# A change to a kernel

A Trainium2 kernel in Tile for eight cores. Each change is traced through the code before it is run; then its result is given, and at the end why.

## The inputs

From the reference program:

~~~python
D_MODEL = 1024
BATCH = 1
SEQ = 512
DEPTH = 2
N_META = 16
GRID_W = 64
N_HEADS = 8
N_KV_HEADS = 2
HEAD_DIM = 128
GQA_GROUP = N_HEADS // N_KV_HEADS
ATTN_WIDTH = N_HEADS * HEAD_DIM
KV_WIDTH = N_KV_HEADS * HEAD_DIM
ROT_HALF = HEAD_DIM // 2
ROPE_THETA = 10000.0
Q_BLOCK = 128
F_GROUPS = 4
F_GROUP_DIM = 128
F_WIDTH = F_GROUPS * F_GROUP_DIM
N_BRANCH = 2
IN_WIDTH = 2 * F_WIDTH + 2 * ATTN_WIDTH + 2 * KV_WIDTH + N_BRANCH * D_MODEL
EPS = 1e-6
kernel_name = "hybrid_fnet_axialgqa_gated_encoder"
_drawn_inputs = setup_float32
def setup_float32(seed: int = 0) -> dict:
    key = jax.random.key(0)
    ks = jax.random.split(key, 12)
    f32 = jnp.float32
    x = jax.random.normal(ks[0], (BATCH, SEQ, D_MODEL), f32)
    meta_tokens = jax.random.normal(ks[1], (N_META, D_MODEL), f32)
    norm_g = 1.0 + 0.02 * jax.random.normal(ks[2], (DEPTH, D_MODEL), f32)
    w_in = jax.random.normal(ks[3], (DEPTH, D_MODEL, IN_WIDTH), f32) * D_MODEL ** -0.5
    b_gate = 0.02 * jax.random.normal(ks[4], (DEPTH, N_BRANCH * D_MODEL), f32)
    q_norm_g = 1.0 + 0.02 * jax.random.normal(ks[5], (DEPTH, HEAD_DIM), f32)
    k_norm_g = 1.0 + 0.02 * jax.random.normal(ks[6], (DEPTH, HEAD_DIM), f32)
    w_fmix = jax.random.normal(ks[7], (DEPTH, F_GROUPS, F_GROUP_DIM, F_GROUP_DIM), f32) * F_GROUP_DIM ** -0.5
    w_fproj = jax.random.normal(ks[8], (DEPTH, F_WIDTH, D_MODEL), f32) * F_WIDTH ** -0.5
    w_aproj = jax.random.normal(ks[9], (DEPTH, ATTN_WIDTH, D_MODEL), f32) * ATTN_WIDTH ** -0.5
    w_out = jax.random.normal(ks[10], (DEPTH, D_MODEL, D_MODEL), f32) * D_MODEL ** -0.5
    return {"x": x, "meta_tokens": meta_tokens, "norm_g": norm_g, "w_in": w_in, "b_gate": b_gate,
            "q_norm_g": q_norm_g, "k_norm_g": k_norm_g, "w_fmix": w_fmix, "w_fproj": w_fproj,
            "w_aproj": w_aproj, "w_out": w_out}
def setup_float32(seed=0):
    import zlib
    import numpy as np
    out = dict(_drawn_inputs(seed))
    spreads = {}
    factors = {'norm_g': 5.81, 'b_gate': 8.0, 'q_norm_g': 8.0, 'k_norm_g': 8.0}
    for name, (base, spread) in spreads.items():
        noise = np.random.default_rng([zlib.crc32(name.encode()), seed]).standard_normal(out[name].shape)
        drawn = base * np.exp(spread * noise) if base else spread * noise
        out[name] = __import__('jax').numpy.asarray(drawn.astype(out[name].dtype))
    for name, factor in factors.items():
        out[name] = (out[name] * factor).astype(out[name].dtype)
    return out
def setup_inputs():
    return {k: jnp.asarray(v).astype(jnp.bfloat16) for k, v in setup_float32(0).items()}
~~~

## The kernel

This version passes the check below.

~~~python
import numpy as np
from concourse import mybir
import concourse.bass as bass
AF = mybir.ActivationFunctionType
ALU = mybir.AluOpType
AX = mybir.AxisListType
fp16 = mybir.dt.float16
bf16 = mybir.dt.bfloat16
f32 = mybir.dt.float32
NC = 8
T = 66
S = 528
SH = 265
KD = 8
EPS = 1e-6
GROUPS = [list(range(8))]
def input_shard_spec():
    eight = ("core_a", "core_b", "hbm")
    return {"x": (None, eight, None), "meta_tokens": (eight, None)}
def _positions():
    ref = np.zeros((NC, T), np.int64)
    for r in range(NC):
        ref[r, :64] = 16 + 64 * r + np.arange(64)
        ref[r, 64:] = 2 * r + np.arange(2)
    return ref
def _constants():
    ref = _positions()
    flat = ref.reshape(-1)
    tok = flat - 16
    row = np.where(tok >= 0, tok // 64, 0).astype(np.float64)
    col = np.where(tok >= 0, tok % 64, 0).astype(np.float64)
    inv = 10000.0 ** (-np.arange(0, 64, 2) / 64.0)
    ang = np.zeros((128, S))
    for d in range(128):
        ang[d] = (row if d < 64 else col) * inv[d % 32]
    full = np.stack([np.cos(ang), np.sin(ang)], axis=1).astype(np.float32)
    own = np.ascontiguousarray(full.reshape(128, 2, NC, T).transpose(0, 2, 1, 3))
    rot = np.zeros((128, 128), np.float16)
    for d in range(128):
        if d % 64 < 32:
            rot[d + 32, d] = -1.0
        else:
            rot[d - 32, d] = 1.0
    order = np.concatenate([ref[:, :64].reshape(-1), ref[:, 64:].reshape(-1)])
    where = {int(v): i for i, v in enumerate(flat)}
    rows = np.array([where[int(v)] for v in order])
    ph = 2 * np.pi * ((flat[:, None] * np.arange(SH)[None, :]) % S) / S
    cm = (np.cos(ph) / np.sqrt(S))[rows].astype(np.float16)
    sm = (np.sin(ph) / np.sqrt(S))[rows].astype(np.float16)
    dd = np.arange(128)
    phd = 2 * np.pi * ((dd[:, None] * dd[None, :]) % 128) / 128
    sc = 0.5 / np.sqrt(128)
    csd = np.zeros((128, 2, 128), np.float16)
    for h in range(2):
        csd[:, h, :64] = np.cos(phd)[:, 64 * h:64 * h + 64] * sc
        csd[:, h, 64:] = -np.sin(phd)[:, 64 * h:64 * h + 64] * sc
    eye = np.eye(128, dtype=np.float16)
    eye_bf = (np.eye(128, dtype=np.uint16) * 0x3F80).view(np.float16)
    pack = np.concatenate([eye_bf, eye, rot, csd.reshape(128, 256)], axis=1)
    return pack, full.astype(np.float16), own, cm, sm
def kernel(tc, ins, outs):
    nc = tc.nc
    x, meta = ins["x"], ins["meta_tokens"]
    w_in, out = ins["w_in"], outs[0]
    pack_n, full_n, own_n, cm_n, sm_n = _constants()
    pack_d, full_d, own_d = nc.inline_tensor(pack_n, name="pack_c"), nc.inline_tensor(full_n, name="rope_c"), nc.inline_tensor(own_n, name="ropeown_c")
    cm_d, sm_d = nc.inline_tensor(cm_n, name="cm_c"), nc.inline_tensor(sm_n, name="sm_c")
    i32 = mybir.dt.int32
    from contextlib import ExitStack
    with ExitStack() as es:
        wp = es.enter_context(tc.sbuf_pool(name="weights", bufs=1))
        sb = es.enter_context(tc.sbuf_pool(name="work", bufs=1))
        pt_pool = es.enter_context(tc.sbuf_pool(name="prob", bufs=2))
        ps2 = es.enter_context(tc.psum_pool(name="ps2", bufs=2))
        ps1 = es.enter_context(tc.psum_pool(name="ps1", bufs=4))
        def big():
            return ps2.tile([128, 2, 512], f32, name="big")
        def small(shape, dt=f32):
            return ps1.tile(shape, dt, name="small")
        def after(inst, earlier):
            tc.add_manual_dep(inst.ins, earlier.ins.name, mybir.DependencyInfo(mybir.DependencyClass.Sync, mybir.DependencyReason.DATA), reason="order of transfers")
        def queued(inst, earlier):
            tc.add_manual_dep(inst.ins, earlier.ins.name, mybir.DependencyInfo(mybir.DependencyClass.NoSync, mybir.DependencyReason.DATA), reason="issue order")
        issued = []
        gate = []
        def dma(out, in_, kb, window=1024):
            d = nc.sync.dma_start(out=out, in_=in_)
            if gate:
                after(d, gate.pop())
                del issued[:-1]
                issued[0] = (issued[0][0], 0)
            room = window - kb
            for e, sz in reversed(issued):
                room -= sz
                if room < 0:
                    after(d, e)
                    break
            if issued:
                queued(d, issued[-1][0])
            issued.append((d, kb))
            return d
        pack = wp.tile([128, 640], fp16, name="pack")
        xo = sb.tile([T, 1024], bf16, name="xo")
        dma(xo[0:64, :], x[0], 0)
        nc.gpsimd.dma_start(out=xo[64:66, :], in_=meta[:, :])
        nc.scalar.dma_start(out=pack[:], in_=pack_d[:, :])
        vec = sb.tile([16, 128], bf16, name="vec")
        vec2 = sb.tile([8, 128], bf16, name="vec2")
        nc.scalar.dma_start(out=vec[0:16, :], in_=ins["norm_g"][:, :].rearrange("l (k p) -> (l k) p", p=128))
        one = sb.tile([128, 1], f32, name="one")
        nc.vector.memset(one[:], 0.0)
        tc.keep_in_program_order(nc.scalar.activation(one[:], one[:], AF.Sqrt))
        ropeo = wp.tile([128, 2, T], f32, name="ropeo")
        nc.gpsimd.dma_start(out=ropeo[:], in_=own_d[:, bass.ds(nc.gpsimd.partition_id(), 1)].rearrange("p o i t -> p (o i) t"))
        nc.scalar.dma_start(out=vec2[0:2, :], in_=ins["q_norm_g"][:, :])
        nc.scalar.dma_start(out=vec2[2:4, :], in_=ins["k_norm_g"][:, :])
        idb = pack[:, 0:128].bitcast(bf16)
        id16, rot = pack[:, 128:256], pack[:, 256:384]
        csd = pack[:, 384:640].rearrange("p (h c) -> p h c", h=2)
        W = [dict(), dict()]
        def load_cols(l, nm, start, n, step=256, tag=None, window=1024):
            t = wp.tile([128, KD, n], bf16, name=f"{nm}{l}", tag=tag or f"{nm}{l}")
            v = w_in[l][:, bass.ds(start, n)].rearrange("(k p) c -> p k c", p=128)
            st = min(KD, max(1, step * 4 // n))
            for a in range(0, KD, st):
                dma(t[:, a:a + st], v[:, a:a + st], st * n // 4, window)
            W[l][nm] = t
        def load_rows(l, nm, src, kt, tag=None):
            t = wp.tile([128, kt, 1024], bf16, name=f"{nm}{l}", tag=tag or f"{nm}{l}")
            v = src[l].rearrange("(k p) c -> p k c", p=128)
            for a in range(kt):
                dma(t[:, a:a + 1], v[:, a:a + 1], 256)
            W[l][nm] = t
        load_cols(0, "k", 2048, 256, window=9999)
        w_q0 = wp.tile([128, KD, 1024], bf16, name="q0", tag="aprojB")
        q0_v = w_in[0][:, 1024:2048].rearrange("(k p) c -> p k c", p=128)
        q0_loads = [dma(w_q0[:, :, 256 * a:256 * a + 256], q0_v[:, :, 256 * a:256 * a + 256], 512, 9999) for a in range(4)]
        pid = nc.sync.partition_id()
        load_cols(0, "fv", pid * 64, 64, window=9999)
        load_cols(0, "v", 2304, 256, window=9999)
        for ll in range(2):
            dma(vec2[4 + 2 * ll:6 + 2 * ll, :], ins["b_gate"][ll, bass.ds(pid * 256, 256)].rearrange("(b c) -> b c", c=128), 1)
        cm = wp.tile([128, 4, SH], fp16, name="cm")
        sm = wp.tile([128, 4, SH], fp16, name="sm")
        cm5 = wp.tile([128, SH], fp16, name="cm5")
        sm5 = wp.tile([128, SH], fp16, name="sm5")
        nc.gpsimd.memset(cm5[:], 0.0)
        nc.gpsimd.memset(sm5[:], 0.0)
        rope = wp.tile([128, 2, S], fp16, name="rope")
        def load_layer_a(l):
            if l == 1:
                load_cols(l, "k", 2048, 256)
                load_cols(l, "v", 2304, 256)
                load_cols(l, "q", pid * 128 + 1024, 128)
                dma(rope[:], full_d[:, :, :], 264)
            if l == 0:
                for t, t5, d in ((cm, cm5, cm_d), (sm, sm5, sm_d)):
                    dma(t[:], d[0:512, :].rearrange("(j p) s -> p j s", p=128), 265)
                    dma(t5[0:16, :], d[512:528, :], 8)
        def load_layer_a2(l):
            if l == 1:
                load_cols(l, "ag", pid * 128 + 2560, 128)
                load_cols(l, "fv", pid * 64, 64)
            load_cols(l, "gt", pid * 256 + 3584, 256)
            if l == 0:
                load_cols(l, "fg", 512, 512)
            t = wp.tile([128, 4, 128], bf16, name=f"fmix{l}")
            dma(t[:], ins["w_fmix"][l].rearrange("g c d -> c g d"), 128)
            W[l]["fmix"] = t
        def load_layer_b(l):
            if l == 1:
                load_cols(l, "fg", 512, 512)
            load_rows(l, "fproj", ins["w_fproj"], 4, tag="fproj")
            load_rows(l, "aproj", ins["w_aproj"], 8, tag="aproj" + "AB"[l])
            load_rows(l, "wout", ins["w_out"], 8, tag="wout")
        onesd = wp.tile([128, 128], bf16, name="onesd")
        nc.vector.memset(onesd[:], 1.0 / 128)
        onesf = wp.tile([128, 128], f32, name="onesf")
        nc.vector.memset(onesf[:], 1.0 / 128)
        onesn = wp.tile([128, 128], bf16, name="onesn")
        nc.vector.memset(onesn[:], 1.0 / 1024)
        mir = wp.tile([128, 1], f32, name="mir")
        nc.vector.memset(mir[0:64], 1.0)
        nc.vector.memset(mir[64:128], -1.0)
        epst = wp.tile([128, 1], f32, name="epst")
        nc.vector.memset(epst[:], EPS)
        def rsqrt(src, shape, nm, pool, bias=None, out=None):
            y = pool.tile(shape, f32, name=nm + "y")
            bias = epst[0:shape[0]] if bias is None else bias
            keep_sq["a"] = nc.scalar.activation(y[:], src, AF.Sqrt, bias=bias)
            z = y if out is None else out
            nc.vector.reciprocal(z[:], y[:])
            return z
        keep_sq = {}
        def table(func, behind):
            a = nc.scalar.activation(one[:], one[:], func)
            queued(a, behind)
            return a
        def exchange(dst, src, stream=None, behind=None, **kw):
            return exchange_n([(dst, src, kw)], stream, behind)
        def exchange_n(parts, stream=None, behind=None, later=()):
            dsts = [p[0] for p in parts] + [p[0] for p in later]
            with tc.collective(replica_groups=GROUPS, shared_outs=dsts, sems=2 if later else 1, stream=stream) as cc:
                sets = [(list(parts), cc.sems[0])] + ([(list(later), cc.sems[1])] if later else [])
                incs = []
                for some, sem in sets:
                    inc = 0
                    for i, (dst, src, kw) in enumerate(some):
                        inc += cc.remote_dma_broadcast_einops(dst, src, remote_sem=sem, **kw)
                        if i == 0 and behind is not None:
                            after(cc.last_trigger, behind)
                    incs.append(inc)
                for (some, sem), inc in zip(sets, incs):
                    cc.wait_inc(sem, inc, acquire=[p[0] for p in some])
                return cc.last_trigger
        ones1 = wp.tile([T, 128], f32, name="ones1")
        nc.vector.memset(ones1[:], 1.0)
        wrm = sb.tile([128, 512], bf16, name="wrm", tag="gsend")
        nc.vector.memset(wrm[:], 0.0)
        def keep_clock(n, cols=512):
            p = big()
            for _ in range(n):
                nc.tensor.matmul(p[:, 0, 0:cols], wrm[:, 0:128], wrm[:, 0:cols], start=True, stop=True)
        keep_clock(7)
        start = big()
        hp = start[:, 0].bitcast(bf16)[:, 0:KD * T].rearrange("p (k t) -> p k t", k=KD)
        vp = start[:, 0].bitcast(bf16)[:, 576:592]
        nc.tensor.transpose(vp, vec[:], idb[0:16, 0:16])
        vt = wp.tile([128, 16], f32, name="vt")
        nc.vector.tensor_copy(vt[:], vp)
        for k in range(KD):
            nc.tensor.transpose(hp[:, k, :], xo[:, k * 128:(k + 1) * 128], idb[0:T, 0:T])
        keep_clock(6, 256)
        rotf = wp.tile([128, 128], f32, name="rotf")
        nc.gpsimd.tensor_copy(rotf[:], rot)
        idf = wp.tile([128, 128], f32, name="idf")
        nc.gpsimd.tensor_copy(idf[:], id16)
        vp2 = start[:, 0].bitcast(bf16)[:, 600:604]
        nc.tensor.transpose(vp2, vec2[0:4, :], idb[0:4, 0:4])
        vt2 = wp.tile([128, 4], f32, name="vt2")
        nc.vector.tensor_copy(vt2[:], vp2)
        qg = wp.tile([128, 2], f32, name="qg")
        nc.vector.tensor_scalar(qg[:], vt2[:, 0:2], 128.0 ** -0.5, None, ALU.mult)
        kg = vt2[:, 2:4]
        kcs = wp.tile([128, 2, 2, T], f32, name="kcs")
        for ll in range(2):
            nc.gpsimd.tensor_scalar(kcs[:, ll], ropeo[:], kg[:, ll:ll + 1], None, ALU.mult)
        qcs = wp.tile([128, 2, T], f32, name="qcs")
        nc.gpsimd.tensor_scalar(qcs[:], ropeo[:], qg[:, 0:1], None, ALU.mult)
        bgt = wp.tile([128, 4], f32, name="bgt")
        h = sb.tile([128, KD, T], f32, name="h0", tag="hA")
        hsrc = hp
        for l in range(2):
            precise = l == 0
            w = W[l]
            ng = vt[:, 8 * l:8 * l + 8]
            hs = sb.tile([128, KD, T], bf16, name="hs")
            hg = sb.tile([128, KD, T], f32, name="hg")
            xh = sb.tile([128, KD, T], fp16, name="xh")
            halves = (slice(0, 4), slice(4, 8))
            for sl in halves:
                nc.vector.tensor_tensor(hg[:, sl], hsrc[:, sl], ng[:, sl].unsqueeze(2).to_broadcast([128, 4, T]), ALU.mult)
            if precise:
                xgh = sb.tile([128, KD, T], bf16, name="xgh")
                xgl = sb.tile([128, KD, T], bf16, name="xgl")
                for sl in halves:
                    nc.scalar.copy(xgh[:, sl], hg[:, sl])
                for sl in halves:
                    nc.vector.tensor_tensor(xgl[:, sl], hg[:, sl], xgh[:, sl], ALU.subtract)
            for sl in halves:
                nc.scalar.activation(hs[:, sl], hsrc[:, sl], AF.Square)
            msp = start[:, 1, 0:T] if precise else small([128, T])[:]
            for k in range(KD):
                nc.tensor.matmul(msp, onesn[:], hs[:, k, :], start=k == 0, stop=k == KD - 1)
            def normalize():
                if precise:
                    nc.gpsimd.tensor_tensor(xh[:], hg[:], rsall[:, 0:T].unsqueeze(1).to_broadcast([128, KD, T]), ALU.mult)
                else:
                    rs = rsqrt(msp, [128, T], "rs", sb)
                    for sl in halves:
                        nc.vector.tensor_tensor(xh[:, sl], hg[:, sl], rs[:].unsqueeze(1).to_broadcast([128, 4, T]), ALU.mult)
            if precise:
                msx = start[0:T, 0, 400:401]
                for k in range(KD):
                    nc.tensor.matmul(msx, hs[:, k, :], onesn[:, 0:1], start=k == 0, stop=k == KD - 1)
                tx = sb.tile([T, 3], f32, name="tx")
                e2t = sb.tile([T, 1], f32, name="e2t")
                nc.vector.tensor_scalar(e2t[:], msx, EPS, EPS * EPS, ALU.mult, ALU.add)
                nc.scalar.activation(tx[:, 0:1], msx, AF.Sqrt, bias=epst[0:T])
                e2d = sb.tile([128, 64], bf16, name="e2d")
                nc.vector.tensor_scalar(e2d[:], msp[:, 0:64], EPS, EPS * EPS, ALU.mult, ALU.add)
                e2 = sb.tile([128, NC, 2], bf16, name="e2")
                nc.vector.tensor_scalar(e2[:], msp[:, 64:66].unsqueeze(1).to_broadcast([128, NC, 2]), EPS, EPS * EPS, ALU.mult, ALU.add)
            else:
                normalize()
            parts_own = [xgh, xgl] if precise else [xh]
            xa2 = [sb.tile([128, NC, 4, T], fp16, name=f"xa{i}") for i in range(2)]
            if not precise:
                rows = [(xa2[i][:], xh[:, 4 * i:4 * i + 4], dict(repeat="R p k t -> S p R k t")) for i in range(2)]
                gate.append(exchange_n(rows[:1], later=rows[1:]))
                load_layer_a2(1)
                load_layer_b(1)
            def xat(k, r0, r1, t0=0, t1=T):
                return xa2[k // 4][:, r0:r1, k % 4, t0:t1]
            if l == 1:
                keep_clock(10)
            kbig = big() if precise else None
            kps = kbig[:, 1, 0:132].rearrange("p (h t) -> p h t", h=2) if precise else small([128, 2, T])[:]
            for hd in range(2):
                n = 0
                for src in parts_own:
                    for k in range(KD):
                        nc.tensor.matmul(kps[:, hd, :], w["k"][:, k, hd * 128:hd * 128 + 128], src[:, k, :],
                                         start=n == 0, stop=n == KD * len(parts_own) - 1)
                        n += 1
            def v_proj():
                vps = kbig[0:T, 1, 256:512] if precise else small([T, 256])[:]
                for k in range(KD):
                    nc.tensor.matmul(vps, xh[:, k, :], w["v"][:, k, :], start=k == 0, stop=k == KD - 1)
                for hd in range(2):
                    vsrc = vps[:, hd * 128:hd * 128 + 128].unsqueeze(1).to_broadcast([T, 4, 128])
                    vc = nc.scalar.copy(vsend[:, 4 * hd:4 * hd + 4, :], vsrc)
                    if precise:
                        queued(vc, hi_done)
            sdt = f32 if precise else bf16
            ones_s = onesf if precise else onesd
            ksq = sb.tile([128, 2, T], sdt, name=f"ksq{l}", tag="ksq")
            nc.scalar.activation(ksq[:], kps, AF.Square)
            pdt = f32 if precise else fp16
            ka = sb.tile([128, 2, 2, T], pdt, name=f"ka{l}", tag="ka")
            for i in range(2):
                nc.vector.tensor_tensor(ka[:, i], kps, kcs[:, l, i:i + 1, :].to_broadcast([128, 2, T]), ALU.mult)
            kaux = kbig[:, 0] if precise else small([128, 264])[:]
            kr = kaux[:, 0:132].rearrange("p (h t) -> p h t", h=2)
            if precise:
                for hd in range(2):
                    nc.tensor.matmul(kaux[0:T, 140 + hd:141 + hd], ksq[:, hd, :], onesf[:, 0:1], start=True, stop=True)
                nc.tensor.matmul(kr, idf[:], ka[:, 0], start=True, stop=False)
                kms_mm = nc.tensor.matmul(kr, rotf[:], ka[:, 1], start=False, stop=True)
                nc.scalar.activation(tx[:, 1:3], kaux[0:T, 140:142], AF.Sqrt, bias=e2t[:])
                ty = sb.tile([T, 3], f32, name="ty")
                nc.vector.reciprocal(ty[:], tx[:])
                dg = sb.tile([T, 3, T], f32, name="dg")
                nc.vector.tensor_tensor(dg[:], idf[0:T, 0:T].unsqueeze(1).to_broadcast([T, 3, T]), ty[:].unsqueeze(2).to_broadcast([T, 3, T]), ALU.mult)
                col_mm = nc.tensor.matmul(kaux[:, 144:342], ones1[:], dg[:].rearrange("p a t -> p (a t)"), start=True, stop=True)
                rsall = sb.tile([128, 3 * T], f32, name="rsall")
                nc.scalar.copy(rsall[:], kaux[:, 144:342])
                krs = rsall[:, T:].rearrange("p (h t) -> p h t", h=2)
                normalize()
            else:
                kms = kaux[:, 132:264].rearrange("p (h t) -> p h t", h=2)
                nc.tensor.matmul(kms, ones_s[:], ksq[:], start=True, stop=True)
                nc.tensor.matmul(kr, id16, ka[:, 0], start=True, stop=False)
                nc.tensor.matmul(kr, rot, ka[:, 1], start=False, stop=True)
                krs = rsqrt(kms, [128, 2, T], "krs", sb)[:]
            nk = 2 if precise else 1
            kf = sb.tile([128, 2, T], f32, name="kf")
            ksend = sb.tile([128, NC, nk, T], fp16, name=f"ksend{l}", tag="ksend")
            nc.vector.tensor_tensor(kf[:], kr, krs, ALU.mult)
            for hd in range(2):
                bsrc = kf[:, hd, :].unsqueeze(1).to_broadcast([128, 4, T])
                nc.scalar.copy(ksend[:, 4 * hd:4 * hd + 4, 0, :], bsrc)
                if precise:
                    nc.vector.tensor_tensor(ksend[:, 4 * hd:4 * hd + 4, 1, :], bsrc, ksend[:, 4 * hd:4 * hd + 4, 0, :], ALU.subtract)
            kT = sb.tile([128, NC, nk, T], fp16, name=f"kT{l}", tag="kT")
            vsend = sb.tile([T, NC, 128], fp16, name="vsend")
            va = sb.tile([128, 4, 128], fp16, name="va")
            v5 = sb.tile([128, 128], fp16, name=f"v5{l}", tag="v5")
            nc.gpsimd.memset(v5[:], 0.0)
            k_parts = [(kT[:], ksend[:], dict(rearrange="R p S i t -> S p R i t"))]
            v_parts = [(va[:], vsend[0:64], dict(rearrange="R (j p) S f -> S (R p) j f", sizes=dict(j=4, p=16))),
                       (v5[112:128], vsend[64:66], dict(rearrange="R p S f -> S (R p) f"))]
            if precise:
                exchange_n(k_parts, stream="kv")
            else:
                v_proj()
                exchange_n(k_parts, stream="kv", later=v_parts)
            qh = sb.tile([128, S], fp16, name="qh")
            qrs = sb.tile([128, 5 if precise else 4], f32, name=f"qrs{l}")
            if precise:
                qs_ = sb.tile([128, 2, NC, 64], fp16, name="qs_")
                qsm = sb.tile([128, NC, 4], fp16, name="qsm")
                sqs, qros, qas = {}, {}, {}
                qsqm = sb.tile([128, NC, 2], bf16, name="qsqm")
                chunks = [(0, 4), (4, 2), (6, 2)]
                qps = {}
                for c0, cn in chunks:
                    qp = small([128, cn, T])
                    for i in range(cn):
                        n = 0
                        for src in parts_own:
                            for k in range(KD):
                                c = (c0 + i) * 128
                                mi = nc.tensor.matmul(qp[:, i, :], w_q0[:, k, c:c + 128], src[:, k, :], start=n == 0, stop=n == 2 * KD - 1)
                                if n == 0 and c0 + i == 1:
                                    queued(mi, kms_mm)
                                if n == 0 and c0 + i == 4:
                                    queued(mi, col_mm)
                                n += 1
                    qps[c0] = qp
                for c0, cn in chunks:
                    qp = qps[c0]
                    hds = slice(c0, c0 + cn)
                    qsq = sb.tile([128, cn, 64], bf16, name=f"qsq{c0}")
                    nc.scalar.activation(qsq[:], qp[:, :, 0:64], AF.Square)
                    nc.scalar.activation(qsqm[:, hds], qp[:, :, 64:66], AF.Square)
                    qa = sb.tile([128, 2, cn, T], f32, name=f"qa{c0}")
                    for i in range(2):
                        nc.vector.tensor_tensor(qa[:, i], qp[:], qcs[:, i:i + 1, :].to_broadcast([128, cn, T]), ALU.mult)
                    qas[c0] = qa
                    for i in range(cn):
                        sqs[c0 + i] = qsq[:, i]
                def rotate(c0, cn):
                    hds = slice(c0, c0 + cn)
                    qro = small([128, cn, T])
                    nc.tensor.matmul(qro[:], idf[:], qas[c0][:, 0], start=True, stop=False)
                    nc.tensor.matmul(qro[:], rotf[:], qas[c0][:, 1], start=False, stop=True)
                    hd_ = nc.scalar.copy(qs_[:, 0, hds, :], qro[:, :, 0:64])
                    nc.vector.tensor_tensor(qs_[:, 1, hds, :], qro[:, :, 0:64], qs_[:, 0, hds, :], ALU.subtract)
                    qros[c0] = (qro, hds)
                    return hd_
                rotate(*chunks[0])
                qms = start[:, 1, 128:152]
                for e in range(2):
                    rows = slice(64 * e, 64 * e + 64)
                    for hh in range(8):
                        nc.tensor.matmul(qms[rows, hh:hh + 1], e2d[:], onesd[:, 0:1], start=True, stop=False)
                        nc.tensor.matmul(qms[rows, hh:hh + 1], sqs[hh], onesd[:, 0:1], start=False, stop=True)
                nc.tensor.matmul(qms[:, 8:24], onesd[:], e2[:].rearrange("p r t -> p (r t)"), start=True, stop=False)
                nc.tensor.matmul(qms[:, 8:24], onesd[:], qsqm[:].rearrange("p r t -> p (r t)"), start=False, stop=True)
                rotate(*chunks[1])
                hi_done = rotate(*chunks[2])
                qr = rsqrt(qms, [128, 24], "qr", sb, bias=0.0)
                q_sq = keep_sq["a"]
                qtm = sb.tile([128, NC, 2], f32, name="qtm")
                for qro, hds in qros.values():
                    nc.vector.tensor_tensor(qtm[:, hds], qro[:, :, 64:66], qr[:, 8 + 2 * hds.start:8 + 2 * hds.stop].rearrange("p (r t) -> p r t", t=2), ALU.mult)
                nc.vector.tensor_copy(qsm[:, :, 0:2], qtm[:])
                nc.vector.tensor_tensor(qsm[:, :, 2:4], qtm[:], qsm[:, :, 0:2], ALU.subtract)
                qm_ = sb.tile([128, 2, NC, 2], fp16, name="qm_")
                rsT = sb.tile([128, NC], f32, name="rsT")
                qTm = sb.tile([128, NC, 4], fp16, name="qTm")
                qT = sb.tile([128, 2, NC, 64], fp16, name="qT")
                rows = [(xa2[i][:], xh[:, 4 * i:4 * i + 4], dict(repeat="R p k t -> S p R k t")) for i in range(2)]
                exchange_n(rows, stream="side", behind=q0_loads[-1])
                tq = exchange_n([(qT[:, 0], qs_[:, 0], dict(rearrange="R p S t -> S p R t")),
                            (qT[:, 1], qs_[:, 1], dict(rearrange="R p S t -> S p R t"))], later=[
                            (rsT[:], qr[:, 0:8], dict(rearrange="R p S -> S p R")),
                            (qTm[:], qsm[:], dict(rearrange="R p S i -> S p R i"))])
                v_proj()
                exchange_n(v_parts, stream="kv")
                hc = nc.scalar.copy(h[:], hp)
                queued(hc, hi_done)
                table(AF.Exp, hc)
                keep_clock(8, 256)
                load_cols(0, "ag", pid * 128 + 2560, 128)
                gate.append(tq)
                load_layer_a(0)
                load_layer_a2(0)
                load_layer_b(0)
                load_layer_a(1)
                qtile = lambda i, j: qT[:, i, 2 * j:2 * j + 2, :].rearrange("p r t -> p (r t)") if j < 4 else qm_[:, i].rearrange("p r t -> p (r t)")
            def f_gate():
                fgp = small([128, 4, T])
                for c in range(4):
                    for k in range(KD):
                        nc.tensor.matmul(fgp[:, c, :], w["fg"][:, k, c * 128:c * 128 + 128], xh[:, k, :], start=k == 0, stop=k == KD - 1)
                fth = sb.tile([128, 4, T], f32, name="fth")
                nc.scalar.activation(fth[:], fgp[:], AF.Tanh, scale=0.5)
                sfg = sb.tile([128, 4, T], f32, name="sfg")
                nc.vector.scalar_tensor_tensor(sfg[:], fth[:], 1.0, fgp[:], ALU.add, ALU.mult)
                return sfg
            def mixing():
                mm = sb.tile([128, NC, 128], fp16, name="mm")
                for half in range(2):
                    mp = small([128, 4, 128])
                    for i in range(4):
                        r = half * 4 + i
                        nc.tensor.matmul(mp[:, i, :], csd[:, r % 2, :], w["fmix"][:, r // 2, :], start=True, stop=True)
                    keep["mm_copy"] = nc.scalar.copy(mm[:, half * 4:half * 4 + 4, :], mp[:])
                return mm
            def project(wt, behind=None):
                res = [small([128, 264]) for _ in range(2)]
                for kh in range(2):
                    for a in range(2):
                        for k in range(4 * kh, 4 * kh + 4):
                            mi = nc.tensor.matmul(res[a][:].rearrange("p (r t) -> p r t", r=4), wt[:, k, :], xat(k, 4 * a, 4 * a + 4), start=k == 0, stop=k == KD - 1)
                            if behind is not None and a == 0 and k == 0:
                                queued(mi, behind)
                return res
            keep = {}
            def fill_own():
                keep["sfg"] = f_gate()
                keep["mm"] = mixing()
            if not precise:
                qp2 = project(w["q"])
                g1 = qg[:, l:l + 1]
                qsq = sb.tile([128, S], bf16, name="qsqb", tag="qa0")
                qa = sb.tile([128, 2, S], fp16, name="qab", tag="qa4")
                qms = small([128, 4])
                for a, qp in enumerate(qp2):
                    cs = slice(264 * a, 264 * a + 264)
                    by = lambda v: v.rearrange("p (r t) -> p r t", r=4)
                    nc.scalar.activation(by(qsq[:, 256 * a:256 * a + 256]), by(qp[:])[:, :, 0:64], AF.Square)
                    for i in range(2):
                        nc.vector.scalar_tensor_tensor(qa[:, i, cs], qp[:], g1, rope[:, i, cs], ALU.mult, ALU.mult)
                    qro = small([128, 264])
                    nc.tensor.matmul(qro[:], id16, qa[:, 0, cs], start=True, stop=False)
                    nc.tensor.matmul(qro[:], rot, qa[:, 1, cs], start=False, stop=True)
                    nc.scalar.copy(by(qh[:, 256 * a:256 * a + 256]), by(qro[:])[:, :, 0:64])
                for j in range(4):
                    nc.tensor.matmul(qms[:, j:j + 1], qsq[:, 128 * j:128 * j + 128], onesd[:, 0:1], start=True, stop=True)
                rsqrt(qms[:], [128, 4], "qrs", sb, out=qrs)
                table(AF.Exp, keep_sq["a"])
                qtile = lambda i, j: qh[:, 128 * j:128 * j + 128]
            sag = sb.tile([128, NC, T], f32, name="sag")
            u = sb.tile([128, 5, 64], fp16, name="u")
            gsend = sb.tile([128, NC, 2, T], fp16, name="gsend")
            gr = sb.tile([128, NC, 2, T], fp16, name="gr")
            pqr = sb.tile([128, NC, T], fp16, name="pqr")
            def fill_ag():
                ath = sb.tile([128, S], f32, name="ath")
                for a, p in enumerate(project(w["ag"], keep["s"])):
                    cs = slice(264 * a, 264 * a + 264)
                    th = nc.scalar.activation(ath[:, cs], p[:], AF.Tanh, scale=0.5)
                    queued(th, keep["exp"])
                    nc.vector.scalar_tensor_tensor(sag[:, 4 * a:4 * a + 4, :].rearrange("p r t -> p (r t)"), ath[:, cs], 1.0, p[:], ALU.add, ALU.mult)
            def fill_fval():
                nc.vector.memset(u[:, 4, :], 0.0)
                xm = sb.tile([128, KD, NC, 2], fp16, name="xm")
                for i in range(2):
                    nc.vector.tensor_copy(xm[:, 4 * i:4 * i + 4].rearrange("p k r t -> p r k t"), xa2[i][:, :, :, 64:66])
                fvp = small([128, 5, 64])
                for i in range(4):
                    for k in range(KD):
                        for e in range(2):
                            nc.tensor.matmul(fvp[64 * e:64 * e + 64, i, :], xat(k, 2 * i + e, 2 * i + e + 1, 0, 64).rearrange("p r t -> p (r t)"), w["fv"][:, k, :], start=k == 0, stop=k == KD - 1)
                for k in range(KD):
                    nc.tensor.matmul(fvp[0:16, 4, :], xm[:, k].rearrange("p r t -> p (r t)"), w["fv"][:, k, :], start=k == 0, stop=k == KD - 1)
                nc.scalar.copy(u[:, 0:4, :], fvp[:, 0:4, :])
                nc.scalar.copy(u[0:16, 4, :], fvp[0:16, 4, :])
            def fill_dft():
                pq = sb.tile([128, NC, T], fp16, name="pq", tag="xgl")
                pqp = small([128, SH])
                for j in range(5):
                    for half, (m4, m5) in enumerate(((cm, cm5), (sm, sm5))):
                        mvt = m4[:, j, :] if j < 4 else m5[:]
                        nc.tensor.matmul(pqp[64 * half:64 * half + 64, :], u[:, j, :], mvt, start=j == 0, stop=j == 4)
                nc.scalar.activation(pq[:, 4:8, 0:64], pqp[:, 256:0:-1].rearrange("p (r t) -> p r t", t=64), AF.Copy, scale=mir[:])
                nc.scalar.copy(pq[:, 0:3, 0:64], pqp[:, 16:208].rearrange("p (r t) -> p r t", t=64))
                nc.vector.tensor_copy(pq[:, 3, 0:57], pqp[:, 208:265])
                nc.vector.tensor_scalar(pq[:, 3, 57:64], pqp[:, 263:256:-1], mir[:], None, ALU.mult)
                nc.vector.tensor_copy(pq[:, :, 64:66], pqp[:, 0:16].rearrange("p (r t) -> p r t", t=2))
                exchange(pqr[:], pq[:], stream="side", rearrange="R p S t -> S p R t")
            def send_gates():
                exchange(gr[:], gsend[:], stream="side", rearrange="R p S b t -> S p R b t")
            def fill_gate(b):
                if b == 0 and l == 0:
                    vp3 = small([128, 8], bf16)
                    nc.tensor.transpose(vp3[:], vec2[:], idb[0:8, 0:8])
                    nc.vector.tensor_scalar(bgt[:], vp3[:, 4:8], 0.5, None, ALU.mult)
                for a, p in enumerate(project(w["gt"][:, :, 128 * b:128 * b + 128])):
                    keep["gate"] = nc.scalar.activation(gsend[:, 4 * a:4 * a + 4, b, :], p[:].rearrange("p (r t) -> p r t", r=4), AF.Tanh,
                                         scale=0.5, bias=bgt[:, 2 * l + b:2 * l + b + 1])
                if b == 1:
                    send_gates()
            og = sb.tile([128, NC, T], fp16, name="og")
            if l == 1:
                nc.gpsimd.memset(og[:, :, 64:66], 0.0)
            tiles = [128, 128, 128, 128, 16]
            def scores(j):
                n = tiles[j]
                sp = big()
                spf = sp[:].rearrange("p a c -> p (a c)")
                terms = [(0, 0)] + ([(1, 0), (0, 1)] if precise else [])
                pieces = [(256 + 256 * a, lambda ki, a=a: kT[:, :, ki, 32 * a:32 * a + 32].rearrange("p r (j t) -> p j r t", j=2), 256) for a in range(2)]
                pieces.append((768, lambda ki: kT[:, :, ki, 64:66], 16))
                for at, mvf, wd in pieces:
                    for i, (qi, ki) in enumerate(terms):
                        o = spf[0:n, at:at + wd]
                        o = o.rearrange("p (j r t) -> p j r t", j=2, r=NC) if wd == 256 else o.rearrange("p (r t) -> p r t", r=NC)
                        keep["s"] = nc.tensor.matmul(o, qtile(qi, j), mvf(ki), start=i == 0, stop=i == len(terms) - 1)
                return spf
            def probs(j, spf, hook=None):
                n = tiles[j]
                sv = spf[0:n, 256:784]
                nm = pt_pool.tile([128, 1], f32, name="nm")
                nc.vector.tensor_reduce(nm[0:n], sv, AX.X, ALU.max, negate=True)
                if hook:
                    hook()
                nb = pt_pool.tile([128, 1], f32, name="nb")
                nc.vector.tensor_tensor(nb[0:n], nm[0:n], qrs[0:n, j:j + 1], ALU.mult)
                pr = pt_pool.tile([128, S], fp16, name="pr")
                sm_ = pt_pool.tile([128, 1], f32, name="sm_")
                keep["exp"] = nc.scalar.activation(pr[0:n], sv, AF.Exp, bias=nb[0:n], scale=qrs[0:n, j:j + 1], accum_out=sm_[0:n])
                rc = pt_pool.tile([128, 1], f32, name="rc")
                nc.vector.reciprocal(rc[0:n], sm_[0:n])
                nc.vector.tensor_scalar(pr[0:n], pr[0:n], rc[0:n], 0.5, ALU.mult, ALU.mult)
                return pr
            def query_scales():
                for e in range(2):
                    ps = slice(64 * e, 64 * e + 64)
                    nc.vector.tensor_copy(qrs[ps, 0:4], rsT[ps].rearrange("p (j e) -> p e j", e=2)[:, e])
                nc.vector.memset(qrs[:, 4:5], 1.0)
                nc.vector.tensor_copy(qm_[:].rearrange("p i r t -> p r i t"), qTm[:].rearrange("p r (i t) -> p r i t", i=2))
            def transposes(j, pr):
                n = tiles[j]
                ptp = small([128, 5, 128], fp16)
                for kj, at in enumerate((0, 128, 256, 384, 400)):
                    nc.tensor.transpose(ptp[:, kj, 0:n], pr[0:n, at:at + 128], id16[0:n, 0:n])
                return ptp
            def values(j, ptp):
                n = tiles[j]
                pt = pt_pool.tile([128, 5, 128], fp16, name="pt")
                nc.scalar.copy(pt[:, :, 0:n], ptp[:, :, 0:n])
                op = small([128, 128])
                for kj in range(5):
                    nc.tensor.matmul(op[:, 0:n], va[:, kj, :] if kj < 4 else v5[:], pt[:, kj, 0:n], start=kj == 0, stop=kj == 4)
                dst = (slice(2 * j, 2 * j + 2), slice(0, 64)) if j < 4 else (slice(0, 8), slice(64, 66))
                nr = 2 if j < 4 else NC
                nc.vector.tensor_tensor(og[:, dst[0], dst[1]], op[:, 0:n].rearrange("p (r t) -> p r t", r=nr), sag[:, dst[0], dst[1]], ALU.mult)
            if l == 0:
                order = [0, 1, 4, 2, 3]
                fills = [fill_fval, fill_dft, lambda: fill_gate(0), lambda: fill_gate(1), None]
            else:
                order = [0, 1, 2, 3]
                fills = [lambda: (fill_fval(), fill_dft()), lambda: fill_gate(0), lambda: fill_gate(1), None]
            nxt = probs(order[0], scores(order[0]), query_scales if l == 0 else None)
            fill_ag()
            for i, j in enumerate(order):
                pr = nxt
                last = i + 1 == len(order)
                if not last:
                    sp_n = scores(order[i + 1])
                ptp = transposes(j, pr)
                if not last:
                    nxt = probs(order[i + 1], sp_n)
                if fills[i]:
                    fills[i]()
                values(j, ptp)
            ogr = sb.tile([128, NC, T], fp16, name="ogr")
            exchange(ogr[:], og[:], rearrange="R p S t -> S p R t")
            fill_own()
            sfg, mm = keep["sfg"], keep["mm"]
            if l == 0:
                table(AF.Sqrt, keep["mm_copy"])
            yp = small([128, 4, T])
            for g in range(4):
                for i in range(2):
                    nc.tensor.matmul(yp[:, g, :], mm[:, 2 * g + i, :], pqr[:, 2 * g + i, :], start=i == 0, stop=i == 1)
            fm = sb.tile([128, 4, T], fp16, name="fm")
            nc.vector.tensor_tensor(fm[:], yp[:], sfg[:], ALU.mult)
            def own_project(wt, src, kt, half):
                p = small([128, 4, T])
                for i in range(4):
                    c = half * 4 + i
                    for k in range(kt):
                        nc.tensor.matmul(p[:, i, :], wt[:, k, c * 128:c * 128 + 128], src[:, k, :], start=k == 0, stop=k == kt - 1)
                return p
            grf = gr[:].rearrange("p r b t -> p (r b) t")
            mt1 = sb.tile([128, KD, T], f32, name="mt1", tag="hg")
            mt2 = sb.tile([128, KD, T], f32, name="mt2", tag="qs_")
            m = sb.tile([128, KD, T], fp16, name="m", tag="xgh")
            for half in range(2):
                s4 = slice(4 * half, 4 * half + 4)
                yf = own_project(w["fproj"], fm, 4, half)
                nc.vector.scalar_tensor_tensor(mt1[:, s4], grf[:, s4], 1.0, yf[:], ALU.add, ALU.mult)
            for half in range(2):
                s4 = slice(4 * half, 4 * half + 4)
                ya = own_project(w["aproj"], ogr, 8, half)
                nc.vector.scalar_tensor_tensor(mt2[:, s4], grf[:, slice(8 + 4 * half, 12 + 4 * half)], 1.0, ya[:], ALU.add, ALU.mult)
                nc.vector.tensor_tensor(m[:, s4], mt1[:, s4], mt2[:, s4], ALU.add)
            if l == 0:
                hn = sb.tile([128, KD, T], f32, name="h1", tag="hB")
                for half in range(2):
                    s4 = slice(4 * half, 4 * half + 4)
                    dl = own_project(w["wout"], m, 8, half)
                    nc.vector.scalar_tensor_tensor(hn[:, s4], dl[:], 0.5, h[:, s4], ALU.mult, ALU.add)
                h = hsrc = hn
        hb = sb.tile([128, KD, T], bf16, name="hb", tag="hA")
        fa = wp.tile([64, 2, NC, 512], bf16, name="fa", tag="aprojA")
        fo = sb.tile([64, 2, 512], bf16, name="fo", tag="xh")
        for half in range(2):
            s4 = slice(4 * half, 4 * half + 4)
            dl = own_project(w["wout"], m, 8, half)
            nc.vector.scalar_tensor_tensor(hb[:, s4], dl[:], 0.5, h[:, s4], ALU.mult, ALU.add)
            p = small([64, 4, 128], bf16)
            for k in range(4):
                nc.tensor.transpose(p[:, k, :], hb[:, half * 4 + k, 0:64], idb[:])
            nc.scalar.copy(fo[:, half, :], p[:].rearrange("p k c -> p (k c)"))
            exchange(fa[:, half], fo[:, half], stream=("side", None)[half], repeat="R p c -> S p R c")
            nc.sync.dma_start(out=out[0].rearrange("(r p) (s c) -> s p r c", p=64, s=2)[half], in_=fa[:, half])
~~~

## The check

Each version is built for the chip and then run in the instruction-level simulator with its race detector on. The run must end, and the outputs must be finite and agree with the reference within bounds. A version can fail by a data race, a semaphore race, a deadlock, NaN or inf, wrong values, a read of memory that it has not written, or a refusal by the build. The simulator fills memory that was never written with NaN and refuses most reads of bytes that still belong to an earlier tile. Tile gives a tile its slot at its first write; tiles of one tag take their slots in the order in which the code first writes them, while other ready work may be reordered; a deadlock over slots is found when the kernel is built.

## Change 1, to the kernel above

~~~diff
--- before.py
+++ after.py
@@ -103,7 +103,7 @@
         xo = sb.tile([T, 1024], bf16, name="xo")
         dma(xo[0:64, :], x[0], 0)
         nc.gpsimd.dma_start(out=xo[64:66, :], in_=meta[:, :])
-        nc.scalar.dma_start(out=pack[:], in_=pack_d[:, :])
+        dma(pack[:], pack_d[:, :], 0)
         vec = sb.tile([16, 128], bf16, name="vec")
         vec2 = sb.tile([8, 128], bf16, name="vec2")
         nc.scalar.dma_start(out=vec[0:16, :], in_=ins["norm_g"][:, :].rearrange("l (k p) -> (l k) p", p=128))
@@ -215,12 +215,12 @@
                 return cc.last_trigger
         ones1 = wp.tile([T, 128], f32, name="ones1")
         nc.vector.memset(ones1[:], 1.0)
-        wrm = sb.tile([128, 512], bf16, name="wrm", tag="gsend")
+        wrm = sb.tile([128, 512], bf16, name="wrm")
         nc.vector.memset(wrm[:], 0.0)
-        def keep_clock(n, cols=512):
-            p = big()
+        def keep_clock(n, cols=512, into=None):
+            p = big()[:, 0] if into is None else into
             for _ in range(n):
-                nc.tensor.matmul(p[:, 0, 0:cols], wrm[:, 0:128], wrm[:, 0:cols], start=True, stop=True)
+                nc.tensor.matmul(p[:, 0:cols], wrm[:, 0:128], wrm[:, 0:cols], start=True, stop=True)
         keep_clock(7)
         start = big()
         hp = start[:, 0].bitcast(bf16)[:, 0:KD * T].rearrange("p (k t) -> p k t", k=KD)
@@ -269,7 +269,8 @@
                     nc.vector.tensor_tensor(xgl[:, sl], hg[:, sl], xgh[:, sl], ALU.subtract)
             for sl in halves:
                 nc.scalar.activation(hs[:, sl], hsrc[:, sl], AF.Square)
-            msp = start[:, 1, 0:T] if precise else small([128, T])[:]
+            msp_t = None if precise else small([128, 512])
+            msp = start[:, 1, 0:T] if precise else msp_t[:, 0:T]
             for k in range(KD):
                 nc.tensor.matmul(msp, onesn[:], hs[:, k, :], start=k == 0, stop=k == KD - 1)
             def normalize():
@@ -303,7 +304,7 @@
             def xat(k, r0, r1, t0=0, t1=T):
                 return xa2[k // 4][:, r0:r1, k % 4, t0:t1]
             if l == 1:
-                keep_clock(10)
+                keep_clock(16, 256, msp_t[:, 256:512])
             kbig = big() if precise else None
             kps = kbig[:, 1, 0:132].rearrange("p (h t) -> p h t", h=2) if precise else small([128, 2, T])[:]
             for hd in range(2):
~~~

### Trace

1. The hunks in order.
 - Hunk 1: the `pack` load moves from `nc.scalar.dma_start` to the helper `dma(pack[:], pack_d[:, :], 0)`, on the sync queue, and adds an entry to `issued`.
 - Hunk 2: `wrm` loses `tag="gsend"` and gets its own SBUF slot in `sb`. `keep_clock` gains `into`, and its default target becomes `big()[:, 0]`.
 - Hunk 3: the layer 1 `msp` becomes columns 0:66 of `msp_t`, a `small([128, 512])` tile.
 - Hunk 4: `keep_clock(10)` on a `big` tile becomes `keep_clock(16, 256, msp_t[:, 256:512])`, in the bank that holds `msp`.

2. The `pack` load. Both sides are [128, 640] fp16, with no cast and no transpose, so a sync-queue DMA is legal. At the call `issued` is `[(xo, 0)]` and `gate` is empty. `room = 1024 - 0`, and the loop subtracts 0, so there is no `after`. `queued` places the load behind `xo`, which waits for nothing. The list becomes `[(xo,0),(pack,0)]`. The next calls, for `k0`, use window 9999 and meet no limit.

3. Could the zero-size entry become a wrong `after` target later? The loop adds an edge only when `room -= sz` goes negative, and a size of 0 cannot cause that crossing. The gate step `del issued[:-1]` keeps only the newest entry, far past `pack`. No backward edge forms.

4. Who reads `pack`? The transposes read it through `idb` or `id16`, the GpSimd copies through `rot` and `id16`, and later matmuls through `csd`, `id16` and `rot`. All go through the same tile `pack`, so Tile puts the completion wait on each first reader. The move does not rely on queue order between scalar and sync. On the scalar queue, `vec` now comes first and writes its own tile. `one` is memset before its Sqrt, as before.

5. Space for the separate `wrm`: 512 bf16 elements are 1024 bytes per partition. The `gsend` slot is set by `gsend` itself, 8·2·66·2 = 2112 bytes, so it does not shrink.
 - The weights pool holds about 122,240 bytes: `aprojA`, `aprojB` and `wout` are 16384 each, the two `fg` are 16384 together, `fproj` is 8192, the two `k`, `v` and `gt` are 8192 per pair, and the rest are small.
 - The work pool comes to about 65,250 bytes with the new slot, and `prob` to 4,928.
 - The total is near 192,400 bytes, against about 208 KiB = 212,992. The margin is some 20 KB, so this closes.

6. Lifetime of `wrm`. Before, `gsend` of layer 0 could take its slot only after the last reader of `wrm`, a keep-clock matmul of layer 1. Now `wrm` has no successor in its slot, so that ordering requirement disappears. `nc.vector.memset(wrm[:], 0.0)` covers all 512 columns, and every call reads at most `wrm[:, 0:512]`. No unwritten bytes are read.
 Is a wait that something needed lost with the shared tag? `gsend` of layer 0 is first written by the Tanh of `fill_gate(0)` and has no earlier data to protect. `gsend` of layer 1 still follows the release of the layer 0 tile, which depends on its exchange. Nothing else relied on the tie.

7. Shapes in `keep_clock`. `big()[:, 0]` is [128, 512], and `p[:, 0:cols]` is 512 or 256 columns in the first bank of the pair, the same bytes as the old `p[:, 0, 0:cols]`. With `into`, `p` is [128, 256] and `cols` is 256. The stationary operand is [128, 128], the moving one [128, 256], and the output [128, 256] f32: legal for TensorE into PSUM. `msp_t` is `None` only in layer 0, and the call stands under `if l == 1`.

8. PSUM space. `small([128, 512])` in f32 is 2048 bytes, one bank. The old tile was already padded to one bank. `ps2` has 2·2 banks and `ps1` has 4, so the total stays 8.

9. Do the fillers damage `msp`? The Trainium skill's PSUM page says a `first_mm` matmul clears the has_written bits of the whole 2 KiB bank on the quadrants written, and leaves data it does not write. Sixteen such matmuls now share the bank with `msp`. The msp group runs k=0 (`start`) to k=7 (`stop`). A filler between k=3 and k=4, say, would make k=4 overwrite the partial sum. Can the scheduler place one there, since columns 256:512 and 0:66 are disjoint?

10. The order of tracing settles it. `normalize()` in the else branch calls `rsqrt(msp, ...)`, whose `nc.scalar.activation(y[:], src, AF.Sqrt, ...)` reads the bank before `keep_clock(16, ...)` is traced. Tile tracks PSUM by bank and serializes a same-bank pair of two engines within one tensor, so filler 0 waits for that Sqrt even though the columns differ. The Sqrt depends on all eight msp matmuls. Hence filler 0 comes after k=7 by dependency, and so do fillers 7 and 15. The accumulation is complete before any bit is cleared.

11. Is there a bank collision? The PSUM page says a TensorE write and a ScalarE read on one bank and quadrant collide whatever the columns. The pair here is the Sqrt over `msp` against filler 0, and the dependency of step 10 separates them. `nc.vector.reciprocal(z[:], y[:])` reads SBUF. No later instruction reads `msp_t`. The fillers among themselves are full-array TensorE writes in issue order, not different row tiles.

12. Are the fillers' results read? No reader of columns 256:512 exists, and columns 66:256 are neither written nor read. The fillers multiply zeros, so no NaN arises.

13. Could slots deadlock? `msp_t` now lives until filler 15. The fillers need only `wrm`, ready since the start, and the Sqrt, which needs the msp matmuls and `epst`. Nothing among them waits for a later `small` tile. The next ones, `kps` and `kaux` of layer 1, can use other slots of the four or wait for a finite chain. A later tile that takes the slot of `msp_t` waits for filler 15, which depends on nothing after itself.

14. The `big` rotation. Layer 1 loses one allocation, so `scores(0)` of layer 1 follows the last `scores` of layer 0 directly. Its slot is released by the probs reads of an earlier score tile. In layer 0, `start` and `kbig` still precede `keep_clock(8, 256)`, which waits for one of them to be released as before; that call is unchanged.

15. Collectives. `exchange_n(rows[:1], later=rows[1:])` in layer 1 is traced before the fillers and touches `xa2` and `xh`, not `msp_t` or `wrm`. No semaphore count in `cc.wait_inc` changes. Moving `pack` to the sync queue adds no remote increment.

16. Weighing. No step left a fault standing. The riskiest new access is the `start=True` filler in the bank of `msp`, which could clear an open group or collide with the Sqrt. It closes on `rs = rsqrt(msp, [128, T], "rs", sb)`, traced earlier: that read is tied to the bank and to the whole msp group. The forecast is that the version passes, with the same numbers.

Verdict before the run: it passes the check (chance of passing: 92 in 100).

### Result

The version passed the check.

## Why change 1 passed

A near version deadlocked:

~~~text
concourse.bass_interp.DeadlockException: Deadlock detected!
Tile v51_1340 (needed by I-1341, InstMemset from kernel.py::371) is waiting for a slot of tag 'v5' of pool 'work' (bufs=1); all of that tag's slots are held by v50_308.
Tile og_1410 (needed by I-1411, InstMemset from kernel.py::571) is waiting for a slot of tag 'og' (without tag= or offset=, a tile's tag is its name) of pool 'work' (bufs=1); all of that tag's slots are held by og_625.
Tile gsend_622 (needed by I-890, InstActivation from kernel.py::565) is waiting for a slot of tag 'gsend' (without tag= or offset=, a tile's tag is its name) of pool 'work' (bufs=1); all of that tag's slots are held by wrm_163.
[cut]
~~~

From that version to this one:

~~~diff
--- before.py
+++ after.py
@@ -216,12 +216,10 @@
         ones1 = wp.tile([T, 128], f32, name="ones1")
         nc.vector.memset(ones1[:], 1.0)
-        wrm = sb.tile([128, 512], bf16, name="wrm", tag="gsend")
+        wrm = sb.tile([128, 512], bf16, name="wrm")
         nc.vector.memset(wrm[:], 0.0)
-        def keep_clock(n, cols=512, behind=None):
-            p = big()
-            for i in range(n):
-                mi = nc.tensor.matmul(p[:, 0, 0:cols], wrm[:, 0:128], wrm[:, 0:cols], start=True, stop=True)
-                if i == 0 and behind is not None:
-                    queued(mi, behind)
+        def keep_clock(n, cols=512, into=None):
+            p = big()[:, 0] if into is None else into
+            for _ in range(n):
+                nc.tensor.matmul(p[:, 0:cols], wrm[:, 0:128], wrm[:, 0:cols], start=True, stop=True)
         keep_clock(7)
         start = big()
@@ -272,7 +270,8 @@
             for sl in halves:
                 nc.scalar.activation(hs[:, sl], hsrc[:, sl], AF.Square)
-            msp = start[:, 1, 0:T] if precise else small([128, T])[:]
+            msp_t = None if precise else small([128, 512])
+            msp = start[:, 1, 0:T] if precise else msp_t[:, 0:T]
             for k in range(KD):
-                msp_mm = nc.tensor.matmul(msp, onesn[:], hs[:, k, :], start=k == 0, stop=k == KD - 1)
+                nc.tensor.matmul(msp, onesn[:], hs[:, k, :], start=k == 0, stop=k == KD - 1)
             def normalize():
                 if precise:
@@ -306,5 +305,5 @@
                 return xa2[k // 4][:, r0:r1, k % 4, t0:t1]
             if l == 1:
-                keep_clock(16, 256, msp_mm)
+                keep_clock(16, 256, msp_t[:, 256:512])
             kbig = big() if precise else None
             kps = kbig[:, 1, 0:132].rearrange("p (h t) -> p h t", h=2) if precise else small([128, 2, T])[:]
~~~

It holds because `wrm`, which the layer 1 fillers read, no longer occupies the slot that `gsend` of layer 0 needs, although those fillers still wait for layer 1 data. The deciding line is `wrm = sb.tile([128, 512], bf16, name="wrm")`.

The near version kept `tag="gsend"` and queued its fillers behind `msp_mm`. That matmul reads `hs`, made from `h1`. `h1` needs `m` and `mt1`, hence `gr`, which the exchange of `gsend` fills. So `gsend_622` waited for `wrm_163`, whose last readers waited for `gsend_622`. The message prints that slot wait, needed by `I-890`; the rest of the cycle is read from the code. The `v51_1340` and `og_1410` waits are layer 1 tiles, likely consequences.

The kernel before the change had the same tag safely. `keep_clock(10)` took a `big` slot but no layer 1 operand. That slot came free after layer 0 softmax work traced before `fill_gate(0)`, so the fillers could run early.

In the new version they share the bank of `msp_t`, so they follow its group and the Sqrt read in `rsqrt(msp, ...)`, traced earlier. With the old tag this would probably close the same cycle (not run). The rule, from the slot rule of the check and the message, is that a one-slot tag is free only after its holder's last use, read or write.

On a chip. No chip run of this version is shown, and a pass in the simulator leaves that open.

The trace in hindsight. Step 6 decided it: "Now `wrm` has no successor in its slot, so that ordering requirement disappears". It treated the old tie only as an ordering that might be lost, and never traced that keeping it would close a cycle through `gr` and `h1`. Step 13 found that the fillers wait for no later `small` tile, but did not link their wait for layer 1 data to step 6, so the main risk was closed by a true line but not named. Steps 9 to 11 rightly closed the shared bank. The result settles, for the simulator, the space sum, the bank order and the slots. The work-pool total in step 5 was stated without its terms, and step 10 rests on Tile's bank tracking.

To carry over. When filler instructions are made to wait for a later layer, follow every tile they read to its tag. If a tile of an earlier layer needs that slot and the fillers depend on its result, the build deadlocks.
